# Opening load of the first x tile: split into interleaved partition sets, with its completion count and its place in the opening block

A Trainium2 kernel in Tile, reviewed for correctness before it was run.

## The reference

~~~python
import numpy as np
def setup_inputs():
    return {
        "x": np.random.randn(8192, 8192).astype(np.float32),
        "y": np.random.randn(8192, 8192).astype(np.float32),
    }
def reference(x: np.ndarray, y: np.ndarray) -> np.ndarray:
    x_norm = np.linalg.norm(x, axis=1, keepdims=True)
    y_norm = np.linalg.norm(y, axis=1, keepdims=True)
    return np.sum(x * y, axis=1) / (x_norm.squeeze() * y_norm.squeeze() + 1e-8)
import numpy as _np_drawn
_drawn = setup_inputs
def setup_inputs():
    _np_drawn.random.seed(166764961)
    return _drawn()
~~~

## The kernel before

This version passed the check below.

~~~python
from contextlib import ExitStack
import concourse.bass as bass
import concourse.tile as tile
from concourse import bass_utils, mybir
from concourse._compat import with_exitstack
FP32 = mybir.dt.float32
U8 = mybir.dt.uint8
ALU = mybir.AluOpType
ACTF = mybir.ActivationFunctionType
AX = mybir.AxisListType
EPS = 1e-8
XX, YY, XY = 0, 1, 2
def first_load_and_last_wait(nc):
    blocks = nc.m.functions[0].blocks
    body = next(b for b in blocks if any(i.opcode == "DMACopy" for i in b.instructions))
    loads = [i for i in body.instructions if i.opcode == "DMACopy"][:2]
    assert not any(i.sync_info.on_wait for i in loads)
    opening = blocks[0]
    head = list(opening.instructions)
    at = 1 + next(n for n, i in enumerate(head)
                  if i.opcode == "ISA" and i.engine == loads[0].engine)
    body.instructions = [i for i in body.instructions if i.name not in {k.name for k in loads}]
    opening.instructions = head[:at] + loads + head[at:]
    closing = blocks[-1]
    for b in blocks:
        waits = [i for i in b.instructions
                 if i.sync_info and any(
                     "stored" in (w.ant_name or "") for w in i.sync_info.on_wait)]
        if waits:
            b.instructions = [i for i in b.instructions if i.name not in {w.name for w in waits}]
            closing.instructions = waits + list(closing.instructions)
class Queue:
    def __init__(self, engine, sem):
        self.engine, self.sem, self.count, self.seen = engine, sem, 0, {}
    def wait(self, *marks):
        need = {}
        for sem, n in marks:
            if self.seen.get(id(sem), 0) < n:
                need[id(sem)] = (sem, max(n, need.get(id(sem), (sem, 0))[1]))
        for key, (sem, n) in need.items():
            self.engine.wait_ge(sem, n)
            self.seen[key] = n
    def done(self, ins):
        ins.then_inc(self.sem, 1)
        self.count += 1
        return self.sem, self.count
@with_exitstack
def kernel_body(
    ctx: ExitStack,
    tc: tile.TileContext,
    x: bass.AP,
    y: bass.AP,
    out: bass.AP,
):
    nc = tc.nc
    nc.at_finalize(first_load_and_last_wait)
    P = nc.NUM_PARTITIONS
    n_rows, K = x.shape
    nt = n_rows // P
    NB, SLOTS = 4, 3
    G = (nt - NB) // 2
    R = G // SLOTS
    SIDE, BANK, VJUNK = 4096, 512, 3072
    HEAD = 16
    CUT = 2 * K - SIDE
    xg = x[0:G * 2 * P, :].rearrange("(r a p j) k -> r a p (j k)", a=SLOTS, p=P, j=2)
    yg = y[0:G * 2 * P, :].rearrange("(r a p j) k -> r a p (j k)", a=SLOTS, p=P, j=2)
    xv = x.rearrange("(t p) k -> t p k", p=P)
    yv = y.rearrange("(t p) k -> t p k", p=P)
    PIECES = [
        [("x", 8192, "A"), ("y", 8192, "A")],
        [("x", 8192, "A"), ("y", 8192, "A")],
        [("x", 8192, "A"), ("y", 4736, "A"), ("y", 3456, "A")],
        [("x", 3968, "A"), ("y", 3200, "A"), ("x", 2176, "A"), ("y", 640, "V"),
         ("y", 1024, "A"), ("y", 1280, "A"), ("x", 896, "A"), ("y", 896, "A"),
         ("x", 768, "A"), ("y", 384, "A"), ("y", 384, "A"), ("x", 384, "V"),
         ("y", 384, "A")],
    ]
    sb = ctx.enter_context(tc.tile_pool(name="sb", bufs=1))
    ps = ctx.enter_context(tc.tile_pool(name="ps", bufs=1, space=bass.MemoryType.PSUM))
    slots = [sb.tile([P, 2 * K], FP32, name=f"slot{s}") for s in range(SLOTS)]
    side = ps.tile([P, SIDE], FP32, name="side")
    junk = sb.tile([P, K], U8, name="junk")
    vjunk = sb.tile([P, VJUNK], U8, name="vjunk")
    gsum = sb.tile([P, 3, R, 2 * SLOTS], FP32, name="gsum")
    gnorm = sb.tile([P, 2, 2 * G], FP32, name="gnorm")
    gden = sb.tile([P, 2 * G], FP32, name="gden")
    part = sb.tile([P, 1], FP32, name="part")
    bsum = sb.tile([P, 3, NB], FP32, name="bsum")
    bnorm = sb.tile([P, 2, NB], FP32, name="bnorm")
    bden = sb.tile([P, NB], FP32, name="bden")
    base = sb.tile([P, 3], FP32, name="base")
    fin = sb.tile([P, 1], FP32, name="fin")
    ident = sb.tile([P, P], FP32, name="ident")
    dummy = sb.tile([P, 1], FP32, name="dummy")
    orow = sb.tile([G, P, 2], FP32, name="orow")
    dots = sb.tile([NB, P], FP32, name="dots")
    orl = sb.tile([NB, P], FP32, name="orl")
    def sem(name):
        return tc.alloc_semaphore(name)
    first = sem("first")
    landed = [sem(f"landed{s}") for s in range(SLOTS)]
    for_act, for_dve = sem("for_act"), sem("for_dve")
    squared, x_squared, y_squared, partial, used = (
        sem(n) for n in ("squared", "x_squared", "y_squared", "partial", "used"))
    act, dve, pe, pool = (
        Queue(e, sem(n)) for e, n in (
            (nc.scalar, "act"), (nc.vector, "dve"), (nc.tensor, "pe"), (nc.gpsimd, "pool")))
    sp = Queue(nc.sync, None)
    def take(engine, s, n=1):
        engine.wait_ge(s, n).then_inc(s, -n)
    def square(src, acc, into=junk):
        return nc.scalar.activation(out=into, in_=src, func=ACTF.Square, accum_out=acc)
    def dot(a, b, acc, into, init=0.0):
        return nc.vector.tensor_tensor_reduce(
            out=into, in0=a, in1=b, scale=1.0, scalar=init, op0=ALU.mult, op1=ALU.add,
            accum_out=acc)
    def load(src, m):
        return nc.sync.dma_start(out=slots[m % SLOTS], in_=src).then_inc(landed[m % SLOTS], 16)
    again = [*landed, for_act, for_dve, squared, x_squared, y_squared, partial]
    class Piece:
        def __init__(self, b, n):
            self.which, self.w, self.engine = PIECES[b][n]
            before = [q for q in PIECES[b][:n] if q[0] == self.which]
            self.i, a = len(before), sum(q[1] for q in before)
            half = slots[b % SLOTS]
            xs, ys = half[:, a:a + self.w], half[:, K + a:K + a + self.w]
            self.x, self.src = xs, xs if self.which == "x" else ys
            self.dram = (xv if self.which == "x" else yv)[nt - NB + b, :, a:a + self.w]
            self.mark = (again.pop() if again and b == NB - 1 else sem(f"piece{b}_{n}"), 16)
    pieces = [[Piece(b, n) for n in range(len(PIECES[b]))] for b in range(NB)]
    with tc.tile_critical():
        nc.sync.dma_start(out=slots[0][0:HEAD], in_=xg[0, 0, 0:HEAD]).then_inc(first, 16)
        nc.sync.dma_start(out=slots[0][HEAD:], in_=xg[0, 0, HEAD:]).then_inc(landed[0], 16)
        load(yg[0, 0], 1)
        load(xg[0, 1], 2)
        with nc.sync.Fori(0, R - 1) as r:
            for m in range(SLOTS, 3 * SLOTS):
                g, src = m // 2, (yg if m % 2 else xg)
                take(nc.sync, used)
                load(src[r + g // SLOTS, g % SLOTS], m)
        for m in range(2 * G - 3, 2 * G):
            sp.wait((used, m - 2 * G + SLOTS + 1))
            g, src = m // 2, (yg if m % 2 else xg)
            load(src[g // SLOTS, g % SLOTS], m)
        nc.tensor.wait_ge(first, 16)
        with nc.tensor.Fori(0, R):
            for m in range(2 * SLOTS):
                take(nc.tensor, landed[m % SLOTS], 16)
                nc.tensor.sem_inc(for_act, 1)
                nc.tensor.sem_inc(for_dve, 1)
        nc.scalar.memzero(dummy).then_inc(squared, 1)
        take(nc.scalar, squared)
        nc.scalar.sqrt(out=dummy, in_=dummy).then_inc(squared, 1)
        take(nc.scalar, squared)
        with nc.scalar.Fori(0, R) as r:
            for m in range(2 * SLOTS):
                s, q, c = slots[m % SLOTS], (YY if m % 2 else XX), m // 2 * 2
                take(nc.scalar, for_act)
                for j in range(2):
                    square(s[:, j * K:(j + 1) * K], gsum[:, q, r, c + j:c + j + 1]).then_inc(
                        squared, 1)
                    take(nc.scalar, squared)
                nc.scalar.sem_inc(y_squared if m % 2 else x_squared, 1)
        with nc.vector.Fori(0, R) as r:
            for a in range(SLOTS):
                xt, yt, c = slots[2 * a % SLOTS], slots[(2 * a + 1) % SLOTS], 2 * a
                take(nc.vector, for_dve)
                nc.vector.tensor_copy(out=side, in_=xt[:, CUT:])
                take(nc.vector, for_dve)
                take(nc.vector, x_squared)
                dot(xt[:, K:CUT], yt[:, K:CUT], part, xt[:, K:CUT]).then_inc(partial, 1)
                dot(xt[:, 0:K], yt[:, 0:K], gsum[:, XY, r, c:c + 1], xt[:, 0:K]).then_inc(
                    used, 1)
                take(nc.vector, partial)
                dot(side, yt[:, CUT:], gsum[:, XY, r, c + 1:c + 2], side, part).then_inc(
                    partial, 1)
                take(nc.vector, partial)
                take(nc.vector, y_squared)
                nc.vector.sem_inc(used, 1)
        pool.done(nc.gpsimd.memset(ident, 0.0))
        pool.wait((pool.sem, 1))
        identity = pool.done(nc.gpsimd.affine_select(
            out=ident, in_=ident, compare_op=ALU.not_equal, fill=1.0, base=0,
            pattern=[[-1, P]], channel_multiplier=1))
        class Ring:
            def __init__(self, tile_, queue):
                self.tile, self.queue, self.at, self.live = tile_, queue, 0, []
            def room(self, w):
                if self.at + w > self.tile.shape[-1]:
                    self.at = 0
                a, self.at = self.at, self.at + w
                old = [k for k in self.live if k[0] < a + w and k[1] > a]
                self.live = [k for k in self.live if k not in old] + [(a, a + w, None)]
                self.queue.wait(*[k[2] for k in old])
                return self.tile[:, a:a + w]
            def done(self, ins):
                a, b, _ = self.live.pop()
                mark = self.queue.done(ins)
                self.live.append((a, b, mark))
                return mark
        manys = {}
        for b in range(NB):
            ny = sum(1 for q in pieces[b] if q.which == "y")
            if ny > 1:
                m = max(len(pieces[b]) - ny, ny - 1 if b == NB - 1 else ny)
                parts = sb.tile([P, 3, m], FP32, name=f"parts{b}")
                manys[b] = parts, pool.done(nc.gpsimd.memset(parts, 0.0))
        ring = {"A": Ring(junk, act), "V": Ring(vjunk, dve)}
        def reciprocal(norm, den, squared, dotted):
            dve.wait(squared, dotted)
            m = dve.done(nc.vector.tensor_mul(out=den, in0=norm[:, 0], in1=norm[:, 1]))
            dve.wait(m)
            m = dve.done(nc.vector.tensor_scalar_add(out=den, in0=den, scalar1=EPS))
            dve.wait(m)
            return dve.done(nc.vector.reciprocal(out=den, in_=den))
        def flat(t):
            return t.rearrange("p q r c -> p q (r c)")
        def take_slot(b):
            if b < SLOTS:
                sp.wait((used, SLOTS + 1 + b))
            else:
                sp.wait(*freed[b - SLOTS])
        freed = {}
        stores = []
        last = NB - 1
        for b in range(NB):
            parts, m_zero = bsum[:, :, b:b + 1], None
            if b in manys:
                parts, m_zero = manys[b]
            take_slot(b)
            for p in pieces[b]:
                nc.sync.dma_start(out=p.src, in_=p.dram).then_inc(p.mark[0], 16)
            marks = []
            xmarks = []
            for n, p in enumerate(pieces[b]):
                chained = b == last and n == len(pieces[b]) - 1
                if not chained:
                    acc = parts[:, XX if p.which == "x" else YY, p.i:p.i + 1]
                    xy, init = parts[:, XY, p.i:p.i + 1], 0.0
                else:
                    dve.wait(*marks)
                    m_base = dve.done(nc.vector.tensor_reduce(
                        out=base, in_=parts, axis=AX.X, op=ALU.add))
                    acc, xy, init = fin, bsum[:, XY, b:b + 1], base[:, XY:XY + 1]
                zero = [m_zero] if m_zero else []
                if p.engine == "A":
                    act.wait(p.mark, *zero)
                    mk = ring["A"].done(square(p.src, acc, ring["A"].room(p.w)))
                else:
                    dve.wait(p.mark, *zero)
                    mk = ring["V"].done(dot(p.src, p.src, acc, ring["V"].room(p.w)))
                marks.append(mk)
                if p.which == "x":
                    xmarks.append((p.mark, mk))
                else:
                    over = p.w > VJUNK
                    dve.wait(p.mark, *zero, *[q[0] for q in xmarks],
                             *([q[1] for q in xmarks] if over else []),
                             *([m_base] if chained else []))
                    if over:
                        mk_dot = dve.done(dot(p.x, p.src, xy, p.x, init))
                    else:
                        mk_dot = ring["V"].done(
                            dot(p.x, p.src, xy, ring["V"].room(p.w), init))
                    marks.append(mk_dot)
                if chained:
                    m_fin, m_dot = mk, marks[-1]
                if b == last and n == 4:
                    act.wait(m_sum)
                    m_norm = act.done(nc.scalar.activation(
                        out=bnorm[:, :, 0:last], in_=bsum[:, 0:2, 0:last], func=ACTF.Sqrt))
                    m_den = reciprocal(bnorm[:, :, 0:last], bden[:, 0:last], m_norm, m_sum)
            if b in manys and b != last:
                dve.wait(*marks)
                m_sum = dve.done(nc.vector.tensor_reduce(
                    out=bsum[:, :, b:b + 1], in_=parts, axis=AX.X, op=ALU.add))
            freed[b] = marks
            if b == 0:
                act.wait(*[k for k in marks if k[0] is act.sem])
                m_norm = act.done(nc.scalar.activation(
                    out=gnorm, in_=flat(gsum)[:, 0:2], func=ACTF.Sqrt))
                m_g = reciprocal(gnorm, gden, m_norm, marks[-1])
                dve.wait(m_g)
                m_g = dve.done(nc.vector.tensor_mul(
                    out=gden, in0=flat(gsum)[:, XY], in1=gden))
                rows = []
                for j in range(2):
                    t = side[0:G, j * BANK:j * BANK + P]
                    pe.wait(identity, m_g)
                    mk = pe.done(nc.tensor.transpose(
                        out=t, in_=gden[:, j:2 * G:2], identity=ident))
                    dve.wait(mk)
                    rows.append(dve.done(nc.vector.tensor_copy(out=orow[:, :, j], in_=t)))
                stored = (sem("stored_groups"), 16)
            if b == 2:
                act.wait(*rows)
                nc.scalar.dma_start(
                    out=out[0:G * 2 * P].rearrange("(g q) -> g q", q=2 * P),
                    in_=orow.rearrange("g p j -> g (p j)")).then_inc(stored[0], 16)
        psl = [side[0:NB, j * BANK:j * BANK + P] for j in range(2, 4)]
        act.wait(m_base)
        m_xn = act.done(nc.scalar.activation(
            out=bnorm[:, 0, last:], in_=base[:, XX:XX + 1], func=ACTF.Sqrt))
        act.wait(m_fin)
        m_yn = act.done(nc.scalar.activation(
            out=bnorm[:, 1, last:], in_=fin, func=ACTF.Sqrt, bias=base[:, YY:YY + 1]))
        pe.wait(identity, m_dot)
        m_xy = pe.done(nc.tensor.transpose(out=psl[0], in_=bsum[:, XY, :], identity=ident))
        act.wait(m_xy)
        m_dots = act.done(nc.scalar.copy(out=dots, in_=psl[0]))
        dve.wait(m_xn, m_yn)
        mk = dve.done(nc.vector.tensor_scalar(
            out=bden[:, last:], in0=bnorm[:, 1, last:], scalar1=bnorm[:, 0, last:],
            scalar2=EPS, op0=ALU.mult, op1=ALU.add))
        dve.wait(mk)
        mk = dve.done(nc.vector.reciprocal(out=bden[:, last:], in_=bden[:, last:]))
        pe.wait(m_den, mk)
        mk = pe.done(nc.tensor.transpose(out=psl[1], in_=bden, identity=ident))
        dve.wait(mk, m_dots)
        mk = dve.done(nc.vector.tensor_mul(out=orl, in0=psl[1], in1=dots))
        sp.wait(mk)
        stored_last = (sem("stored_last"), 16)
        nc.sync.dma_start(
            out=out.rearrange("(t p) -> t p", p=P)[nt - NB:, :], in_=orl).then_inc(
                stored_last[0], 16)
        sp.wait(stored, stored_last)
_INS = ['x', 'y']
_OUTS = [((8192,), 'float32')]
def kernel(**inputs):
    import numpy as _np
    import concourse.bacc as _bacc
    import concourse.tile as _tile
    from concourse import mybir as _mybir
    from concourse.bass_utils import run_bass_kernel_spmd as _run
    nc = _bacc.Bacc("TRN2", target_bir_lowering=False, num_devices=1)
    arrays, args = {}, []
    for name in _INS:
        a = _np.ascontiguousarray(inputs[name])
        if a.dtype.kind in "iu":
            a = a.astype(_np.int64)
        arrays[f"in_{name}_dram"] = a
        args.append(nc.dram_tensor(f"in_{name}_dram", a.shape, _mybir.dt.from_np(a.dtype), kind="ExternalInput").ap())
    for i, (shape, dtype) in enumerate(_OUTS):
        dt = _mybir.dt.from_np(_np.dtype(dtype))
        args.append(nc.dram_tensor(f"out_{i}_dram", shape, dt, kind="ExternalOutput").ap())
    with _tile.TileContext(nc) as tc:
        kernel_body(tc, *args)
    r = _run(nc, [arrays], core_ids=[0])
    got = tuple(r.results[0][f"out_{i}_dram"] for i in range(len(_OUTS)))
    return got[0]
~~~

## The change

The first x tile is fetched by four transfers of 16, 16, 32 and 64 interleaved partitions instead of a 16-row head and a 112-row remainder. Small transfers go first, so data starts to move early, and all four are hoisted into the opening block. They count on `landed[0]`, which removes the separate `first` semaphore. TensorE absorbs 48 of the 64 counts before its loop, and the first trip takes the remaining 16 as usual.

~~~diff
--- before.py
+++ after.py
@@ -12,9 +12,9 @@
 XX, YY, XY = 0, 1, 2
 def first_load_and_last_wait(nc):
     blocks = nc.m.functions[0].blocks
     body = next(b for b in blocks if any(i.opcode == "DMACopy" for i in b.instructions))
-    loads = [i for i in body.instructions if i.opcode == "DMACopy"][:2]
+    loads = [i for i in body.instructions if i.opcode == "DMACopy"][:4]
     assert not any(i.sync_info.on_wait for i in loads)
     opening = blocks[0]
     head = list(opening.instructions)
     at = 1 + next(n for n, i in enumerate(head)
@@ -60,9 +60,8 @@
     NB, SLOTS = 4, 3
     G = (nt - NB) // 2
     R = G // SLOTS
     SIDE, BANK, VJUNK = 4096, 512, 3072
-    HEAD = 16
     CUT = 2 * K - SIDE
     xg = x[0:G * 2 * P, :].rearrange("(r a p j) k -> r a p (j k)", a=SLOTS, p=P, j=2)
     yg = y[0:G * 2 * P, :].rearrange("(r a p j) k -> r a p (j k)", a=SLOTS, p=P, j=2)
     xv = x.rearrange("(t p) k -> t p k", p=P)
@@ -97,9 +96,8 @@
     dots = sb.tile([NB, P], FP32, name="dots")
     orl = sb.tile([NB, P], FP32, name="orl")
     def sem(name):
         return tc.alloc_semaphore(name)
-    first = sem("first")
     landed = [sem(f"landed{s}") for s in range(SLOTS)]
     for_act, for_dve = sem("for_act"), sem("for_dve")
     squared, x_squared, y_squared, partial, used = (
         sem(n) for n in ("squared", "x_squared", "y_squared", "partial", "used"))
@@ -129,10 +127,11 @@
             self.dram = (xv if self.which == "x" else yv)[nt - NB + b, :, a:a + self.w]
             self.mark = (again.pop() if again and b == NB - 1 else sem(f"piece{b}_{n}"), 16)
     pieces = [[Piece(b, n) for n in range(len(PIECES[b]))] for b in range(NB)]
     with tc.tile_critical():
-        nc.sync.dma_start(out=slots[0][0:HEAD], in_=xg[0, 0, 0:HEAD]).then_inc(first, 16)
-        nc.sync.dma_start(out=slots[0][HEAD:], in_=xg[0, 0, HEAD:]).then_inc(landed[0], 16)
+        for start, step in ((0, 8), (4, 8), (2, 4), (1, 2)):
+            nc.sync.dma_start(
+                out=slots[0][start::step], in_=xg[0, 0, start::step]).then_inc(landed[0], 16)
         load(yg[0, 0], 1)
         load(xg[0, 1], 2)
         with nc.sync.Fori(0, R - 1) as r:
             for m in range(SLOTS, 3 * SLOTS):
@@ -142,9 +141,9 @@
         for m in range(2 * G - 3, 2 * G):
             sp.wait((used, m - 2 * G + SLOTS + 1))
             g, src = m // 2, (yg if m % 2 else xg)
             load(src[g // SLOTS, g % SLOTS], m)
-        nc.tensor.wait_ge(first, 16)
+        take(nc.tensor, landed[0], 48)
         with nc.tensor.Fori(0, R):
             for m in range(2 * SLOTS):
                 take(nc.tensor, landed[m % SLOTS], 16)
                 nc.tensor.sem_inc(for_act, 1)
~~~

## The check

The check is the build for the chip, then a run in the instruction-level simulator with its race detector on. The run must end, and the outputs must be finite and agree with the reference within bounds. The ways it can end:

A. it passes
B. a data race: two accesses to the same memory (SBUF, PSUM or DRAM) that nothing orders, a PSUM bank conflict among them
C. a semaphore race: a wait that different increments can meet, or an increment or clear that is not ordered with a wait and can change what the wait sees
D. deadlock or hang: instructions wait on each other for ever, whether the build finds the cycle, the simulator stops, or the run times out
E. NaN or inf turns up in an output or on the way
F. wrong values: finite, but they differ from the reference by more than the check allows
G. a read of memory that was never written or still holds another tile's data, or an access out of bounds
H. the build refuses the kernel: no space, an operand or instruction that the hardware rules do not allow, or a check of the builder such as low-precision accumulation
I. the chip stops the program with an error

## The review, before the run

**Coverage of the split.** `(0, 8)` writes partitions 0, 8, …, 120, which is 16 of them. `(4, 8)` writes 4, 12, …, 124, another 16. `(2, 4)` writes 2, 6, …, 126, which is 32, and `(1, 2)` writes the 64 odd ones. These sets are disjoint and total 128. Source and destination use the same `start::step`, so each row lands in its own partition. No byte of `slots[0]` is left unwritten.

**Overlap between the four writes.** Their bounding ranges interleave, but no element is shared. The version before already had `orow[:, :, 0]` and `orow[:, :, 1]` written by two VectorE copies with no wait that orders one after the other, and it passed. Strided footprints therefore appear to be compared exactly.

**Legality.** The partition step is in dim 0 of a DMA pattern. The rule of exactly one row per step is for compute engines, and the DMA warning concerns partition steps in later dims. Each row is 16384 fp32, or 64 KiB, as before. A builder objection to a stepped partition slice is a small risk.

**Hoisting.** `[:4]` picks the first four `DMACopy` instructions of the body, which are exactly the four new transfers. None has a wait, so the assert holds. The insertion point is unchanged and SP order is kept. `load(yg[0, 0], 1)` and `load(xg[0, 1], 2)` stay in the body. No use of `HEAD` or `first` remains.

**Total counts on `landed[0]`.** The opening gives 4 × 16 = 64. `take(nc.tensor, landed[0], 48)` removes 48 and the trip at m = 0 removes 16, leaving 0. The next increment comes from the m = 3 load, behind `take(nc.sync, used)`. That in turn follows VectorE's `for_dve` takes, which follow both TensorE takes. So there is no hang, no underflow and no leftover for the later reuse through `again`. `for_act` and `for_dve` are raised only after all 64 counts, so consumers see complete data.

**Order of those counts: the least trusted place.** Four transfers are in flight at once on one semaphore, and the first wait asks for only 48. Any three can supply it, or on the chip partial counts from all four. The Trainium skill's page on DMA bandwidth and descriptors says that completion is not FIFO per issuing engine. It also says that two in-flight DMAs sharing a semaphore make an intermediate threshold ambiguous.

The last increment is also unordered with the wait at 48 and its −48. It may come before the wait passes (value 64, then 16) or after it (48, then 0, then 16). The numeric result is the same either way, but which increments meet which wait is not determined. That is what a semaphore race check looks for.

**Comparison with sharing that passed.** `used`, `for_act` and `for_dve` also receive increments while another engine is taking. In the main loops each has one incrementing engine whose increments are ordered (for `used`, VectorE takes `partial` before its `sem_inc`), so the k-th take always matches the k-th increment. DMA completions have no such order. In the old code each `landed[s]` had one transfer in flight, the next gated by `used`. The head had its own `first`, and the tail pieces on the same SP queue each have their own semaphore. The new code is the only place where a wait threshold lies below the total of several DMAs in flight. A single wait for 64 would have needed all four.

**What could save it.** If the detector treats one issuing queue as completing in order, 48 means the first three transfers and 16 means the fourth, and the version passes.

**The rest.** PSUM `side`, the rings, the tail, the numerics and the SBUF budget are untouched. One small semaphore is gone. No new NaN path or stale read appears, since nothing reads `slots[0]` before the second take.

Chances: A 0.28, B 0.05, C 0.57, D 0.03, E 0.01, F 0.01, G 0.01, H 0.03, I 0.01.

Forecast: C

## The result

The version failed with a semaphore race.

~~~text
SemaphoreRace: PE (I-114) waits for semaphore $100 landed0 >= 48, which can be met by SP (I-83) (incremented it to 16), SP (I-84) (incremented it to 32), SP (I-85) (incremented it to 48) and also by SP (I-84) (incremented it to 32), SP (I-85) (incremented it to 48), SP (I-86) (incremented it to 64): on hardware the wait may pass after either.
~~~

## The repair

A later version passed the same check. Against the failing version:

~~~diff
--- before.py
+++ after.py
@@ -97,6 +97,7 @@
     orl = sb.tile([NB, P], FP32, name="orl")
     def sem(name):
         return tc.alloc_semaphore(name)
+    first = sem("first")
     landed = [sem(f"landed{s}") for s in range(SLOTS)]
     for_act, for_dve = sem("for_act"), sem("for_dve")
     squared, x_squared, y_squared, partial, used = (
@@ -130,7 +131,8 @@
     with tc.tile_critical():
         for start, step in ((0, 8), (4, 8), (2, 4), (1, 2)):
             nc.sync.dma_start(
-                out=slots[0][start::step], in_=xg[0, 0, start::step]).then_inc(landed[0], 16)
+                out=slots[0][start::step], in_=xg[0, 0, start::step]).then_inc(
+                    landed[0] if step == 2 else first, 16)
         load(yg[0, 0], 1)
         load(xg[0, 1], 2)
         with nc.sync.Fori(0, R - 1) as r:
@@ -142,7 +144,7 @@
             sp.wait((used, m - 2 * G + SLOTS + 1))
             g, src = m // 2, (yg if m % 2 else xg)
             load(src[g // SLOTS, g % SLOTS], m)
-        take(nc.tensor, landed[0], 48)
+        nc.tensor.wait_ge(first, 48)
         with nc.tensor.Fori(0, R):
             for m in range(2 * SLOTS):
                 take(nc.tensor, landed[m % SLOTS], 16)
~~~

## Which parts matter

Each of these was run through the same check:

- only the part of the repair at lines 100 to 100 (from `landed = [sem(f"landed{s}") for s in range(SLOTS)]`) of the failing version: failed with a semaphore race, as before
- the repair without its part at lines 133 to 133 (from `out=slots[0][start::step], in_=xg[0, 0, start::step]).then_inc(landed[`) of the failing version: deadlocked ("DeadlockException: Deadlock detected! / simulate(): machine quiescent with 5 timeline(s) still parked — deadlock: /   core 0 I-116: parked on SemWait { wait: SyncWait { sync_type: semaphore, id: 100, ant_name: Some("first"), wait_mode: sem_ge_imm, wait_value: Some(48), wait_reg: None }, receive_overhead_ns: 12 }")
- the repair without its part at lines 145 to 145 (from `take(nc.tensor, landed[0], 48)`) of the failing version: deadlocked ("DeadlockException: Deadlock detected! / simulate(): machine quiescent with 5 timeline(s) still parked — deadlock: /   core 0 I-114: parked on SemWait { wait: SyncWait { sync_type: semaphore, id: 101, ant_name: Some("landed0"), wait_mode: sem_ge_imm, wait_value: Some(48), wait_reg: None }, receive_overhead_ns: 12 }")

## Why

**The fault.** The four opening transfers all count on one semaphore: `out=slots[0][start::step], in_=xg[0, 0, start::step]).then_inc(landed[0], 16)`. No wait separates them on SP, so all four can be in flight together, and they bring 4 × 16 = 64. TensorE's first wait, `take(nc.tensor, landed[0], 48)`, asks for only 48 of these. Any three of the four completions are enough.

The message says this with two examples. I-83, I-84 and I-85 meet `>= 48`, and so do I-84, I-85 and I-86. In the second set the wait passes without I-83. The simulator does not treat the issue order on SP as a completion order, so it cannot tell which three increments the wait stands for.

The total is consistent. After 48 are taken, the first trip of TensorE's loop takes the remaining 16 at m = 0. The next load that counts on `landed[0]`, at m = 3, sits behind `take(nc.sync, used)`. That depends on VectorE work which TensorE releases only after both takes. The failure is therefore ambiguity at a partial threshold, not a wrong count.

**The repair.** The increment becomes `landed[0] if step == 2 else first`. The transfers with steps 8, 8 and 4 add 48 to `first`, and the 64-partition transfer alone adds 16 to `landed[0]`. The wait becomes `nc.tensor.wait_ge(first, 48)`, which equals everything `first` ever receives, so all three transfers must complete in whatever order. The 16 taken in the first trip can come only from the fourth transfer. Each of these two waits now has exactly one set of increments that meets it. This removes the ambiguity rather than hiding it from the check.

**What the part runs show.**

- Adding `first = sem("first")` alone leaves the race, because nothing uses it.
- With the declaration and the new wait but the old increment, all four transfers count on `landed[0]` and nothing ever increments `first`. TensorE stays parked before its loop on `first` >= 48.
- With the declaration and the new increment but the old wait, `landed[0]` receives only 16 from the opening. TensorE waits for 48 before its loop. The next increment of `landed[0]` comes from the m = 3 load, later on SP. That load needs `used` from VectorE, and VectorE needs `for_dve`, which TensorE raises inside the loop it has not reached. The cycle closes.

In this repair the increment and the wait must therefore change together, and both need the declaration. Dropping only the declaration was not run.

**What has nothing to do with it.** The interleaved partition split, the `[:4]` hoist and the removal of `HEAD` stay as they are in the version that passed. Sharing a semaphore among several transfers is also not the fault in itself: three still share `first`, and the wait there asks for their full sum.

**Not settled.** Waiting for 64 on `landed[0]` before subtracting 48 should also make the matching unique, but this was not run. The tool reported only the wait for 48. Whether it would also object to the 16 taken in the first trip is not shown.

## On a chip

By the code's counts, probably no wrong data here: no consumer is released until 48 and then 16 have been taken, which needs all 64 counts, and no other load can supply any of them. The Trainium skill's DMA page does say that completion is not FIFO per issuing engine and that in-flight transfers sharing a semaphore fill one another's counts, so the ambiguity is real on hardware and could do harm if anything read `slots[0]` after the first wait and before the second. No chip run is shown.

## The review in hindsight

The review named the fault and the letter. The step that decided it was "Four transfers are in flight at once on one semaphore, and the first wait asks for only 48", followed by "The numeric result is the same either way, but which increments meet which wait is not determined." It kept the total, which is right, apart from the matching of increments to waits, which is not unique.

The comparison with sharing that had passed was also sound for the main loops: there `used`, `for_act` and `for_dve` each have a single incrementing engine whose increments are ordered, while DMA completions have no such order. Its remaining escape, a detector that "treats one issuing queue as completing in order", is ruled out by the message, which lists a set without I-83. The remark that "A single wait for 64 would have needed all four" points to the principle the repair uses: wait for the full sum.

## What to carry to other kernels

When one transfer is split into several that share a semaphore, compare each wait's threshold with the highest value the semaphore can reach before that wait passes: what it already holds plus all increments that can be in flight. When nothing orders the transfers in flight, a threshold below that value but above what the semaphore already holds can be met by different subsets, and issuing from one queue does not order the completions. A correct final total does not remove that ambiguity; for transfers in flight together with nothing to order them, check that each wait asks for everything its semaphore can have received by then, and put parts that are waited for separately on separate semaphores. Change the increments and the waits together, since each change without the other deadlocked here.
